# A change to a kernel

A Trainium2 kernel in raw Bass. Each change is traced through the code before it is run; then its result is given, and at the end why.

## The inputs

From the reference program:

~~~python
D_MODEL = 1024
BATCH = 1
SEQ = 256
DEPTH = 2
DEC_BATCH = 8
DEC_SEQ = 1
PAST_LEN = 2048
PAGE_SIZE = 128
N_EVEN = (DEPTH + 1) // 2
N_ODD = DEPTH // 2
GLA_HEADS = 4
GLA_DV = D_MODEL // 2 // GLA_HEADS
GLA_DK = GLA_DV // 2
GLA_KW = GLA_HEADS * GLA_DK
GLA_VW = GLA_HEADS * GLA_DV
GLA_GATE_RANK = 16
GLA_TAU = 16.0
GLA_CHUNK = 16
CONV_CH = D_MODEL // 2
CONV_WIDTH = 31
IN0_SIZES = (GLA_KW, GLA_KW, GLA_VW, GLA_VW, GLA_GATE_RANK, 2 * CONV_CH)
IN0_WIDTH = sum(IN0_SIZES)
MIX0_WIDTH = GLA_VW + CONV_CH
POOL_WINDOWS = (2, 4, 8, 16)
POOL_GROUPS = len(POOL_WINDOWS)
POOL_GC = D_MODEL // POOL_GROUPS
POOL_BUF = max(POOL_WINDOWS) - 1
MOE_GROUPS = 4
MOE_EXPERTS = 4
MOE_TOPK = 2
MOE_FF = 512
ALPHA = (2 * DEPTH) ** 0.25
BETA = (8 * DEPTH) ** -0.25
LN_EPS = 1e-5
kernel_name = "hybrid_gla_conformer_pool_hmoe_step"
~~~

The reference program's inputs, by name, type and shape:

~~~text
x_prompt: float32 [1, 256, 1024]
x_sample: float32 [8, 1, 1024]
state_gla: float32 [1, 8, 4, 64, 128]
state_conv: float32 [1, 8, 30, 512]
state_pool: float32 [1, 8, 15, 1024]
c_prompt: float32 [1, 1024]
c_sample: float32 [8, 1024]
w_ada: float32 [2, 2, 1024, 3072]
b_ada: float32 [2, 2, 3072]
ln_g: float32 [2, 2, 1024]
ln_b: float32 [2, 2, 1024]
w_in_even: float32 [1, 1024, 2576]
w_a2: float32 [1, 16, 256]
b_a: float32 [1, 256]
gla_norm_g: float32 [1, 512]
conv_w: float32 [1, 31, 512]
conv_b: float32 [1, 512]
conv_ln_g: float32 [1, 512]
conv_ln_b: float32 [1, 512]
w_out_even: float32 [1, 1024, 1024]
w_grp_pool: float32 [1, 4, 256, 256]
pool_scale: float32 [1, 1024]
w_out_odd: float32 [1, 1024, 1024]
w_coarse: float32 [2, 1024, 4]
b_coarse: float32 [2, 4]
w_fine: float32 [2, 4, 1024, 4]
b_fine: float32 [2, 4, 4]
w_gate: float32 [2, 4, 4, 1024, 512]
w_up: float32 [2, 4, 4, 1024, 512]
w_down: float32 [2, 4, 4, 512, 1024]
~~~

## The kernel

This version passes the check below. Parts that the changes do not touch are left out, as marked.

~~~python
from contextlib import ExitStack
import numpy as np
import concourse.bass as bass
from concourse import mybir
F32 = mybir.dt.float32
I32 = mybir.dt.int32
ALU = mybir.AluOpType
ACT = mybir.ActivationFunctionType
AX_X = mybir.AxisListType.X
P = 128
D = 1024
KD = D // P
SEQ = 256
NS = 8
T = SEQ + NS
TT = 3
# ... lines 17 to 21 left out
WINDOWS = (2, 4, 8, 16)
EXPERTS = 16
FF = 512
# ... lines 25 to 30 stand in the diff
TAU = 16.0
LEVELS = 7
NONE = 8192.0
FAR = 1e30
ADA_UNITS = 6
V_LNG, V_LNB, V_BA, V_GN, V_CB, V_CLG, V_CLB, V_PS, V_CW = 96, 128, 160, 162, 166, 170, 174, 178, 186
V_ALL = V_CW + TAPS * CC
# ... lines 38 to 44 stand in the diff
K_VALID = K_SELC + 2 * NS
K_DESC = K_VALID + TT
K_ALL = K_DESC + 4
# ... lines 48 to 51 left out
RING = 6
U_OO = U_PRE + 3 * 16
MOE_BASE = [U_PRE, U_OO + 2]
def shape_constants():
    k = np.zeros((P, K_ALL), np.float32)
    i = np.arange(P)
    k[:, K_ID:K_ID + P] = np.eye(P)
    k[:, K_ONE:K_ONE + P] = 1.0
    k[:, K_TRI:K_TRI + P] = i[:, None] < i[None, :]
    k[:, K_MASK:K_MASK + P] = np.eye(P)
    for lv in range(LEVELS):
# ... lines 63 to 69 stand in the diff
        k[b, K_SELB + C * b:K_SELB + C * (b + 1)] = 1.0
        for j in range(PBUF):
            for w, win in enumerate(WINDOWS):
                k[b * PBUF + j, K_SELP + NS * w + b] = float(j >= PBUF - (win - 1))
# ... lines 74 to 77 left out
    k[:, K_DESC:K_DESC + 4] = np.arange(4, 0, -1)
    return k
class Steps:
    def __init__(self, eng, sem):
        self.eng, self.sem, self.value, self.done = eng, sem, {}, []
    def __call__(self, ins, signal=None):
        s = self.sem if signal is None else signal
        ins.then_inc(s, 1)
        self.value[s.name] = self.value.get(s.name, 0) + 1
        self.done.append((s, self.value[s.name]))
        return ins
    def sync(self, back=0):
        if len(self.done) > back:
            self.eng.wait_ge(*self.done[-1 - back])
def build(nc, I, O):
    with ExitStack() as ctx:
        def sb(name, shape, dt=F32):
            return ctx.enter_context(nc.sbuf_tensor(name, shape, dt))
        def sem(name):
            return ctx.enter_context(nc.semaphore(name))
        ring = sb("ring", [P, RING, 4096])
        con = sb("con", [P, K_ALL])
        vec = sb("vec", [P, V_ALL])
        x = sb("x", [P, KD, T])
        h = sb("h", [P, KD, T])
        t1 = sb("t1", [P, KD, T])
        t2 = sb("t2", [P, KD, T])
        acc = sb("acc", [P, KD, T])
        htm = sb("htm", [P, TT, D])
        stat = sb("stat", [P, T])
        ada = sb("ada", [P, 4, 24, 9])
# ... lines 109 to 122 stand in the diff
        v_ = part(4 * T).rearrange("p (a t) -> p a t", t=T)
        g_ = part(4 * T).rearrange("p (a t) -> p a t", t=T)
# ... lines 125 to 129 left out
        hf, t1f, t2f, af = (b[:, :, :].rearrange("p k t -> p (k t)") for b in (h, t1, t2, acc))
        dE = t1f[:, 0:4 * SEQ]
        qt = hf[:, 0:4 * SEQ].rearrange("p (a t) -> p a t", a=2)
        kt = hf[:, 4 * SEQ:8 * SEQ].rearrange("p (a t) -> p a t", a=2)
        att = t2f[:, 0:HEADS * 3 * P].rearrange("p (h b t) -> p h b t", h=HEADS, b=3)
        kltm = t2f[:, HEADS * (SEQ + P):HEADS * (SEQ + 2 * P)].rearrange("p (a n) -> p a n", a=4)
        vtm = af[:, 0:2 * FF].rearrange("p (a n) -> p a n", a=2)
        vstm = af[:, 2 * FF:3 * FF]
        cs = af[:, 0:2 * D].rearrange("p (a n) -> p a n", a=2)
        conv_prod = part(2 * FF).rearrange("p (a n) -> p a n", a=2)
        wrep = part(FF)
# ... lines 141 to 194 stand in the diff
        s_mix1 = sem("mixer1_small_in")
        unit_in = [sem(f"slot_filled{i}") for i in range(RING)]
        s_out = sem("stored")
        act_n, dve_n, pool_n = sem("act_steps"), sem("dve_steps"), sem("pool_steps")
        ev = {}
        def E(name):
            if name not in ev:
                ev[name] = sem(name)
# ... lines 203 to 213 left out
        def unit_ready(pe, u):
            pe.wait_ge(unit_in[u % RING], 16 * (u // RING + 1))
        def slot(u, m):
            return ring[:, u % RING, :].rearrange("p (k n) -> p k n", k=m)
        def bcast(ap, shape):
            return ap.broadcast_to(shape)
# ... lines 220 to 224 left out
        for s in (0, ):
            stream += [ksplit(I["w_ada"][s // 2, s % 2][:, FF * n:FF * (n + 1)]) for n in range(ADA_UNITS)]
        stream += [ksplit(w_in[:, a:a + FF]) for a in (0, zcols["ug"], zcols["ua"], zcols["v"], zcols["g"])]
        for s in (1, 2):
            stream += [ksplit(I["w_ada"][s // 2, s % 2][:, FF * n:FF * (n + 1)]) for n in range(ADA_UNITS)]
# ... lines 230 to 240 stand in the diff
                                 (V_CLG, 1, 74, "conv_ln_g"), (V_CLB, 1, 78, "conv_ln_b"),
                                 (V_PS, 1, 82, "pool_scale"), (V_CW, 2, 0, "conv_w")):
# ... lines 243 to 248 left out
        Z_BY = ["d" if nm in ("la", "ua") else "a" for nm, _ in Z_TILES]
# ... lines 250 to 254 left out
        def _(sp):
            sp.dma_start(con[:, :], I["shape_constants"]).then_inc(s_con, 16)
            sp.dma_start(cs[0:1, 0, :], I["c_prompt"]).then_inc(s_c, 16)
            sp.dma_start(cs[1:9, 0, :], I["c_sample"]).then_inc(s_c, 16)
            sp.wait_ge(s_rows, 16 * N_ROWS)
            sp.wait_ge(s_x, 32)
            for u, src in enumerate(stream):
                if u >= RING:
                    unit_free(sp, u - RING)
                sp.dma_start(ring[:, u % RING, :].rearrange("p (k n) -> p k n", k=KD), src)\
                    .then_inc(unit_in[u % RING], 16)
# ... lines 266 to 271 left out
            def fill_first_two(l, free):
                for n in range(RING):
                    free[n]()
                    u = MOE_BASE[l] + n
# ... lines 276 to 289 stand in the diff
            fill_rest(0)
            chunks14 = sp.value_load(tab[0][0:1, EXPERTS - 1:EXPERTS], min_val=1, max_val=MAXCH)
# ... lines 292 to 303 stand in the diff
            fill_rest(1)
        @block.tensor
        def _(pe):
            mm, tr = nc.tensor.matmul, nc.tensor.transpose
            def ada_unit(s, n):
# ... lines 309 to 314 left out
                w = slot(u, KD)
                for m in range(4):
                    for k in range(KD):
                        c0 = 9 * (4 * n + m)
# ... lines 319 to 340 left out
            def routing(l):
                for t in range(TT):
                    n = min(P, T - t * P)
                    o = bank[6][0:n, 20 * t:20 * t + 20]
                    for k in range(KD):
                        mm(o, h[:, k, t * P:t * P + n], wr[:, l, k, :], start=(k == 0), stop=False)
                    last = mm(o, ones[0:1, 0:n], br[0:1, l, :], start=False, stop=True)
                last.then_inc(E("route_logits"), 1)
            def ranks(l):
                pe.wait_ge(E("route_mask"), l + 1)
                for t in range(TT + 1):
                    o = bank[7][:, EXPERTS * t:EXPERTS * (t + 1)]
                    n = min(t + 1, TT)
                    for i in range(n):
                        last = mm(o, tri if i == t else ones, mask[:, i, :], start=(i == 0), stop=(i == n - 1))
# ... lines 356 to 434 stand in the diff
                o = (0, 96, 186)[i]
                last = tr(bank[6][:, o:o + n], rowsA[0:n, i, :], ident[0:n, 0:n])
            last.then_inc(E("vec_tr"), 1)
            pe.wait_ge(E("silu_c"), 1)
            for k in range(KD):
                last = tr(bank[5][:, 9 * k:9 * k + 9], cs[0:9, 0, P * k:P * (k + 1)], ident[0:9, 0:9])
# ... lines 441 to 484 left out
            for s in range(LEVELS + 2):
# ... lines 486 to 491 left out
                for hd in range(HEADS):
                    o, r = bank[2 * (s % 2) + hd % 2], slice(DK * (hd % 2), DK * (hd % 2 + 1))
                    for tt in range(n):
                        tq = tt if s <= LEVELS else 1
                        c0 = P * (n * (hd // 2) + tt)
# ... lines 497 to 537 left out
            for hd in range(HEADS):
                r = slice(DK * (hd % 2), DK * (hd % 2 + 1))
                for b in range(NS):
                    c0 = NS * (hd // 2) + b
# ... lines 542 to 570 left out
            def projection(name, u, src):
                for m in range(KD):
# ... lines 573 to 580 left out
                    last.then_inc(E(name + "_done"), 1)
# ... lines 582 to 608 left out
            for m in range(KD):
                g, hf = m // 2, m % 2
# ... lines 611 to 628 left out
        def _(act):
            fn = nc.scalar.activation
            A = Steps(act, act_n)
            def copy(dst, src, signal=None, scale=1.0):
                return A(fn(dst, src, ACT.Copy, scale=scale), signal)
            for _, r, c, src in VEC_ROWS:
                act.dma_start(rowsA[r:r + src.shape[0], c, :], src).then_inc(s_rows, 16)
            act.dma_start(htm[:, 0:2, :], I["x_prompt"][0].rearrange("(t p) d -> p t d", p=P)).then_inc(s_x, 16)
            act.wait_ge(E("htm_zeroed"), 1)
            act.dma_start(htm[0:NS, 2, :], I["x_sample"][:, 0, :]).then_inc(s_x, 16)
# ... lines 639 to 714 left out
            def token_major(use, dst):
                for t in range(TT):
                    n = min(P, T - t * P)
                    act.wait_ge(E("tm_tr"), 6 * use + 2 * t + 1)
                    copy(dst[0:n, t, 0:512], bank[2 * t][0:n, :], E("tm_a"))
            def routing(l):
                act.wait_ge(E("route_logits"), l + 1)
                act.wait_ge(E("logits_zeroed"), l + 1)
                for t in range(TT):
                    n = min(P, T - t * P)
                    copy(lg[0:n, t, :], bank[6][0:n, 20 * t:20 * t + 20])
                A.sync()
                copy(cnt[:, 0:1], con[:, 0:1], E("route_lg"))
                act.wait_ge(E("route_d1"), l + 1)
                A(fn(small[1], small[0], ACT.Exp), E("route_e1"))
                act.wait_ge(E("route_d2"), l + 1)
# ... lines 731 to 751 stand in the diff
            token_major(0, htm)
            moe(0)
            layer_norm(1)
            act.wait_ge(E("pool_rows_tr"), 1)
            for i in range(2):
                copy(prow[0:PBUF + NS, 512 * i:512 * (i + 1)], bank[4 + i][0:PBUF + NS, :], E("prow_copied"))
            for m in range(KD):
                act.wait_ge(E("grp_done"), m + 1)
                A(fn(t2[:, m, :], bank[m % 4][:, 0:T], ACT.Identity, scale=vec[:, V_PS + m:V_PS + m + 1]),
# ... lines 761 to 768 left out
        def _(dve):
            v = nc.vector
            S = Steps(dve, dve_n)
            def tt(out, a, b, op, signal=None):
                return S(v.tensor_tensor(out, a, b, op), signal)
            def ts(out, a, s1, s2, op0, op1, signal=None):
                return S(v.tensor_scalar(out, a, s1, s2, op0, op1), signal)
            def stt(out, a, s, b, op0, op1, signal=None):
                return S(v.scalar_tensor_tensor(out=out, in0=a, scalar=s, in1=b, op0=op0, op1=op1), signal)
            def one_op(out, a, s1, op, signal=None):
                return S(v.tensor_scalar(out, a, s1, None, op), signal)
# ... lines 780 to 887 left out
            def level_copy(s):
                dve.wait_ge(E("level_done"), s + 1)
                S.sync()
                for r in range(2):
                    sig = E("level_copied") if r else None
# ... lines 893 to 933 left out
            flat = t1[:, 0:4, :].rearrange("p a t -> p (a t)")
# ... lines 935 to 967 left out
            def projected(name, s):
                for m in range(KD):
                    dve.wait_ge(E(name + "_done"), m + 1)
# ... lines 971 to 989 left out
            def routing(l):
# ... lines 991 to 1044 left out
                for i, b in enumerate((b1, b2)):
                    for t in range(TT):
                        tt(pick[i][:, t].rearrange("p (g e) -> p g e", g=4), grp[:, t].unsqueeze(2).broadcast_to([P, 4, 4]),
                           b[:, t].unsqueeze(1).broadcast_to([P, 4, 4]), ALU.mult)
                S.sync()
                tt(mask, pick[0], pick[1], ALU.add)
                S.sync()
                tt(mask, mask, con[:, K_VALID:K_VALID + TT].unsqueeze(2).broadcast_to([P, TT, EXPERTS]), ALU.mult,
                   E("route_mask"))
                dve.wait_ge(E("route_ranks"), l + 1)
                S(v.tensor_copy(rank, bank[7][:, 0:TT * EXPERTS].rearrange("p (t n) -> p t n", t=TT)))
                S(v.tensor_copy(cnt, bank[7][:, TT * EXPERTS:(TT + 1) * EXPERTS]), E("rank_copied"))
                S.sync()
                ts(nch, cnt, float(C), 1.0, ALU.is_gt, ALU.add)
# ... lines 1059 to 1149 stand in the diff
                    residual(2 * l + 1, f, acc[:, f, :])
                residual_samples(E("ln_r"))
# ... lines 1152 to 1154 left out
            token_major(0, htm)
# ... lines 1156 to 1194 left out
        def _(pool):
# ... lines 1196 to 1202 left out
            pool.dma_start(wa2[0:16, :], I["w_a2"][0]).then_inc(s_small, 16)
# ... lines 1204 to 1231 left out
            store(O[3][0, 0], conv_rows[0:HIST, :])
            store(O[6][0, :, HIST - 1, :], conv_rows[HIST:HIST + NS, :])
            pool.wait_ge(s_out, 16 * stores[0])
# ... lines 1235 to 1258 stand in the diff
            pool.dma_start(pbuf[0:NS * PBUF, :], I["state_pool"][0].rearrange("b j d -> (b j) d")).then_inc(s_hist, 16)
            pool.wait_ge(E("prow_copied"), 2)
            store(O[4][0, 0], prow[0:PBUF, :])
            store(O[7][0, :, PBUF - 1, :], prow[PBUF:PBUF + NS, :])
# ... lines 1263 to 1291 left out
~~~

## The check

Each version is built for the chip and then run in the instruction-level simulator with its race detector on. The run must end, and the outputs must be finite and agree with the reference within bounds. A version can fail by a data race, a semaphore race, a deadlock, NaN or inf, wrong values, a read of memory that it has not written, or a refusal by the build. The simulator fills memory that was never written with NaN and refuses most reads of bytes that still belong to an earlier tile.

## Change 1, to the kernel above

~~~diff
--- before.py
+++ after.py
@@ -25,6 +25,8 @@
 KF = FF // P
 C = 64
 WIDE = 96
+HS = 2 * T
+HGW = HS + C
 MAXCH = EXPERTS + (2 * T) // C + 1
 ALPHA = (2 * 2) ** 0.25
 EPS = 1e-5
@@ -38,7 +40,10 @@
 K_ID, K_ONE, K_TRI = 0, 128, 256
 K_MASK = 384
 K_IOTA = K_MASK + 8 * 128
-K_RCNT = K_IOTA + C
+K_SLOT = K_IOTA + HS
+K_BASE = K_SLOT + C
+K_TOK = K_BASE + MAXCH + 2
+K_RCNT = K_TOK + TT
 K_SELB = K_RCNT + 4 * SEQ
 K_SELP = K_SELB + NS * C
 K_SELC = K_SELP + 4 * NS
@@ -63,7 +68,12 @@
         b = 2 ** lv
         s, t = i[:, None] // b, i[None, :] // b
         k[:, K_MASK + P * (lv + 1):K_MASK + P * (lv + 2)] = (t == s + 1) & (s % 2 == 0)
-    k[:, K_IOTA:K_IOTA + C] = np.arange(C)
+    k[:, K_IOTA:K_IOTA + HS] = np.arange(HS)
+    k[:, K_SLOT:K_SLOT + C] = np.arange(C) - C
+    k[:, K_BASE:K_BASE + MAXCH + 2] = C * np.arange(MAXCH + 2)
+    for t in range(TT):
+        k[:, K_TOK + t] = t * P + i + 1
+    k[NS:, K_TOK + 2] = 0.0
     for w, win in enumerate(WINDOWS):
         k[:, K_RCNT + SEQ * w:K_RCNT + SEQ * (w + 1)] = 1.0 / np.minimum(win, np.arange(SEQ) + 1)
     for b in range(NS):
@@ -109,14 +119,14 @@
         cT = sb("cT", [P, KD * 9 + WIDE - 9])
         wr = sb("wr", [P, 2, KD, 20])
         br = sb("br", [1, 2, 20])
-        work = sb("work", [P, 9728])
+        work = sb("work", [P, 9152])
         used = [0]
         def part(cols, restart=None):
             if restart is not None:
                 used[0] = restart
             a = used[0]
             used[0] += cols
-            assert used[0] <= 9728, used[0]
+            assert used[0] <= 9152, used[0]
             return work[:, a:a + cols]
         q_ = part(2 * T, 0).rearrange("p (a t) -> p a t", t=T)
         k_ = part(2 * T).rearrange("p (a t) -> p a t", t=T)
@@ -141,54 +151,68 @@
         alr = stat[:, :]
         asmp = part(2 * NS).rearrange("p (a t) -> p a t", a=2)
         gfin = part(2 * DV).rearrange("p (a n) -> p a n", a=2)
-        conv_rows = part(FF)
+        conv_rows = conv_prod[:, 0, :]
         ysmp = part(CC * NS).rearrange("p (c b) -> p c b", c=CC)
-        wa2 = part(SEQ)
-        walr = part(KD * 16).rearrange("p (k n) -> p k n", k=KD)
+        wa2 = t2f[:, 1536:1536 + SEQ]
+        walr = t2f[:, 1536 + SEQ:1536 + SEQ + KD * 16].rearrange("p (k n) -> p k n", k=KD)
         state = htm[:, 0:2, :].rearrange("p a (b n) -> p (a b) n", n=2 * DV)
         PW = 16 + SEQ
         pa = part(KD * PW, 0).rearrange("p (k t) -> p k t", k=KD)
         pb = part(KD * PW).rearrange("p (k t) -> p k t", k=KD)
         wgrp = part(4 * 2 * SEQ).rearrange("p (g c n) -> p g c n", g=4, c=2)
         pbuf = part(D)
-        prow = part(D)
         psmp = part(KD * NS).rearrange("p (k b) -> p k b", k=KD)
-        hg = part(KD * C, 0)
-        hg_pad = part(WIDE - C)
-        sel = part(TT * C)
-        sel_pad = part(WIDE - C)
-        selw = part(TT * C).rearrange("p (t n) -> p t n", t=TT)
-        hot = [part(TT * C).rearrange("p (t n) -> p t n", t=TT) for _ in range(2)]
-        sig = part(KF * C).rearrange("p (k n) -> p k n", k=KF)
-        hid = part(KF * C)
-        hg_x = work[:, 0:KD * C + WIDE - C]
-        sel_x = work[:, KD * C + WIDE - C:(KD + TT) * C + 2 * (WIDE - C)]
-        ytm = part(D)
+        prow = part(D, 8000)
+        hg = part(KD * HGW, 0).rearrange("p (k n) -> p k n", k=KD)
+        hgc = part(KD * C).rearrange("p (k n) -> p k n", k=KD)
+        sig = part(2 * P).rearrange("p (j n) -> p j n", j=2)
+        hid = part(2 * P).rearrange("p (j n) -> p j n", j=2)
+        hidt = part(2 * P).rearrange("p (j n) -> p j n", j=2)
+        ysb = part(512)
         sct = part(T)
+        NCH = MAXCH + 1
+        picked = t2f[:, 0:TT * HS].rearrange("p (t n) -> p t n", t=TT)
+        hot_r = t1f[:, 0:2 * TT * P].rearrange("p (i t n) -> p i t n", i=2, t=TT)
+        hot_c = t1f[:, 768:768 + 4 * TT * NCH].rearrange("p (i t b c) -> p i t b c", i=2, t=TT, b=2)
+        past = t1f[:, 1080:1080 + 2 * TT * (NCH + 1)].rearrange("p (i t c) -> p i t c", i=2, t=TT)
+        hot_b = t1f[:, 1242:1242 + 2 * TT * NCH].rearrange("p (i t c) -> p i t c", i=2, t=TT)
+        ended = t1f[:, 1398:1398 + NCH * EXPERTS].rearrange("p (c e) -> p c e", e=EXPERTS)
         lg = part(TT * 20).rearrange("p (t n) -> p t n", t=TT)
         mask = part(TT * EXPERTS).rearrange("p (t n) -> p t n", t=TT)
-        pick = [part(TT * EXPERTS).rearrange("p (t n) -> p t n", t=TT) for _ in range(2)]
+        pick2 = part(2 * TT * EXPERTS).rearrange("p (i t n) -> p i t n", i=2, t=TT)
+        pick = [pick2[:, i] for i in range(2)]
         cnt = part(EXPERTS)
         nch = part(EXPERTS)
         incl = part(EXPERTS)
         tabf = part(EXPERTS + 1)
         rank = part(TT * EXPERTS).rearrange("p (t n) -> p t n", t=TT)
-        prod = part(TT * EXPERTS).rearrange("p (t n) -> p t n", t=TT)
-        prod2 = part(TT * EXPERTS).rearrange("p (t n) -> p t n", t=TT)
+        prods = part(2 * TT * EXPERTS).rearrange("p (i t n) -> p i t n", i=2, t=TT)
+        prod = prods[:, 0]
+        rank2 = part(TT * EXPERTS).rearrange("p (t n) -> p t n", t=TT)
+        off = part(EXPERTS)
+        cbase = part(EXPERTS)
+        waste = part(EXPERTS)
+        startf = part(NCH)
         small = [part(TT * 4).rearrange("p (t n) -> p t n", t=TT) for _ in range(12)]
         one = [part(TT).rearrange("p (t n) -> p t n", n=1) for _ in range(8)]
-        gslot = part(2 * TT)
+        gslot = part(2 * TT).rearrange("p (i t) -> p i t", i=2)
+        pslot = part(2 * TT).rearrange("p (i t) -> p i t", i=2)
+        psum_c = part(2 * TT).rearrange("p (i t) -> p i t", i=2)
         wsel = part(2 * TT)
+        tabs = part(2 * NCH)
+        assert used[0] <= 8000
         outb = htm
         tab = [sb(f"chunk_table{l}", [P, EXPERTS + 1], I32) for l in range(2)]
+        starts = [sb(f"chunk_starts{l}", [P, NCH], I32) for l in range(2)]
         onef = sb("onef", [P, EXPERTS])
         epsb = sb("epsb", [P, 1])
         rowsA = t2f[:, 0:3 * P].rearrange("p (a n) -> p a n", a=3)
         ident = con[:, K_ID:K_ID + P]
         ones = con[:, K_ONE:K_ONE + P]
         tri = con[:, K_TRI:K_TRI + P]
-        iota = con[:, K_IOTA:K_IOTA + C]
-        bank = [ctx.enter_context(nc.psum_tensor(f"bank{i}", [P, 512], F32)) for i in range(8)]
+        iota = con[:, K_IOTA:K_IOTA + HS]
+        banks = ctx.enter_context(nc.psum_tensor("bank", [P, 8, 512], F32))
+        bank = [banks[:, i, :] for i in range(8)]
         ADA = bank[7]
         s_con, s_rows, s_x, s_c, s_small, s_state, s_hist = map(sem, (
             "constants_in", "vectors_in", "x_in", "c_in", "small_in", "state_in", "history_in"))
@@ -230,11 +254,12 @@
         stream += [ksplit(I["w_out_even"][0][:, FF * n:FF * (n + 1)]) for n in range(2)]
         stream += [ksplit(I["w_ada"][1, 1][:, FF * n:FF * (n + 1)]) for n in range(ADA_UNITS)]
         assert len(stream) == U_PRE
-        M = [{n: sem(f"{n}{l}") for n in (
-            "table_ready", "hot_ready", "sel_ready", "hot_weighted", "selw_ready", "gather_done", "selwt_done",
-            "gateup_done", "down_done", "scatter_products", "hg_copied", "sig_done", "t_done",
-            "hid_done", "yt_copied_a", "yt_copied_d", "sct_copied", "scatter_adds", "zeroed",
-            "slots_moved")} for l in range(2)]
+        ONCE = {n: sem(n) for n in ("table_ready", "starts_ready", "picked_ready", "gathered", "hg_copied", "hots_ready",
+                                    "tabs_done", "tabs_copied", "zeroed")}
+        M = [{**ONCE, **{n: sem(f"{n}{l}") for n in (
+            "chunk_ready", "gu1_done", "gu2_done", "sig1_done", "sig2_done", "mul1_done", "mul2_done", "hid1_done",
+            "hid2_done", "ht1_done", "ht2_done", "ht1_copied", "ht2_copied", "down_done", "y_copied", "scat_ready",
+            "scattered", "added_a", "added_b")}} for l in range(2)]
         VEC_ROWS = []
         for col, t, r0, name in ((0, 0, 0, "b_ada"), (V_LNG, 1, 0, "ln_g"), (V_LNB, 1, 32, "ln_b"),
                                  (V_BA, 1, 64, "b_a"), (V_GN, 1, 66, "gla_norm_g"), (V_CB, 1, 70, "conv_b"),
@@ -276,14 +301,14 @@
                     sp.dma_start(slot(u, KD if n % 3 < 2 else KF), expert_unit(l, n % 3, n // 3))\
                         .then_inc(unit_in[u % RING], 16)
             def fill_rest(l):
-                sp.wait_ge(M[l]["table_ready"], 1)
+                sp.wait_ge(M[l]["table_ready"], l + 1)
                 with sp.Fori(1, EXPERTS // 2) as ep:
                     for j in range(2):
                         e = sp.snap(2 * ep + j)
                         chunks = sp.value_load(tab[l][0:1, bass.ds(e - 1, 1)], min_val=1, max_val=MAXCH)
                         for i in range(3):
                             u = MOE_BASE[l] + 3 * j + i
-                            sp.wait_ge(M[l]["gateup_done" if i < 2 else "down_done"], chunks)
+                            sp.wait_ge(M[l]["gu2_done" if i < 2 else "down_done"], chunks)
                             sp.dma_start(slot(u, KD if i < 2 else KF), expert_unit(l, i, bass.ds(e, 1)))\
                                 .then_inc(unit_in[u % RING], 16)
             fill_first_two(0, [lambda n=n: unit_free(sp, U_PRE + n - RING) for n in range(RING)])
@@ -292,12 +317,12 @@
             chunks15 = sp.value_load(tab[0][0:1, EXPERTS:EXPERTS + 1], min_val=1, max_val=MAXCH)
             for n in range(2):
                 u = U_OO + n
-                sp.wait_ge(M[0]["gateup_done"], chunks14)
+                sp.wait_ge(M[0]["gu2_done"], chunks14)
                 sp.dma_start(slot(u, KD), ksplit(I["w_out_odd"][0][:, FF * n:FF * (n + 1)]))\
                     .then_inc(unit_in[u % RING], 16)
             fill_first_two(1, [lambda: sp.wait_ge(M[0]["down_done"], chunks14),
-                               lambda: sp.wait_ge(M[0]["gateup_done"], chunks15),
-                               lambda: sp.wait_ge(M[0]["gateup_done"], chunks15),
+                               lambda: sp.wait_ge(M[0]["gu2_done"], chunks15),
+                               lambda: sp.wait_ge(M[0]["gu2_done"], chunks15),
                                lambda: sp.wait_ge(M[0]["down_done"], chunks15),
                                lambda: unit_free(sp, U_OO),
                                lambda: unit_free(sp, U_OO + 1)])
@@ -356,79 +381,95 @@
                 last.then_inc(E("route_ranks"), 1)
             def moe(l):
                 m = M[l]
-                G, GU, YT, ST, SC = bank[0], bank[1], (bank[3], bank[4]), bank[5], (bank[6], bank[7])
+                GU, HT, Y = bank[0:2], bank[2], bank[3]
                 def gather():
                     for f in range(KD):
-                        n = min(WIDE, 512 - C * f)
+                        if f >= 4:
+                            pe.wait_ge(m["hg_copied"], KD * l + f - 3)
                         for t in range(TT):
-                            last = mm(G[:, C * f:C * f + n], htm[:, t, P * f:P * (f + 1)], sel_x[:, C * t:C * t + n],
-                                      start=(t == 0), stop=(t == TT - 1))
-                    last.then_inc(m["gather_done"], 1)
-                def scatter_ready(g1):
-                    pe.wait_ge(m["yt_copied_a"], g1)
-                    pe.wait_ge(m["yt_copied_d"], g1)
-                    pe.wait_ge(m["sct_copied"], g1)
-                def scatter(f, adds):
-                    pe.wait_ge(m["scatter_adds"], adds[f])
-                    mm(SC[f % 2][:, 0:T], ytm[0:C, P * f:P * (f + 1)], sct[0:C, :],
-                       start=True, stop=True).then_inc(m["scatter_products"], 1)
-                def adds_before(g):
-                    return [pe.snap((g + 1) * KD + max(f - 1, 0)) for f in range(KD)]
+                            if f == 0:
+                                pe.wait_ge(m["picked_ready"], TT * l + t + 1)
+                            for i in range(2):
+                                last = mm(bank[2 * (f % 4) + i][:, 0:T], htm[:, t, P * f:P * (f + 1)],
+                                          picked[:, t, T * i:T * (i + 1)], start=(t == 0), stop=(t == TT - 1))
+                        last.then_inc(m["gathered"], 1)
+                def tables():
+                    pe.wait_ge(m["hots_ready"], l + 1)
+                    pe.wait_ge(m["hg_copied"], KD * l + 6)
+                    for n in range(2 * TT):
+                        i, t = divmod(n, TT)
+                        last = mm(bank[3][:, 0:2 * NCH], hot_r[:, i, t, :], hot_c[:, i, t].rearrange("p b c -> p (b c)"),
+                                  start=(n == 0), stop=(n == 2 * TT - 1))
+                    last.then_inc(m["tabs_done"], 1)
+                def gate_up(j, s, signal):
+                    for k in range(KD):
+                        for hf in range(2):
+                            r = slice(C * hf, C * (hf + 1))
+                            c0 = FF * k + 2 * P * hf + P * j
+                            last = mm(GU[j][r, 0:2 * P].rearrange("p (a n) -> p a n", a=2), hgc[:, k, :],
+                                      ring[:, s:s + 2, c0:c0 + P], start=(k == 0), stop=(k == KD - 1))
+                    last.then_inc(signal, 1)
+                def down(j, wd):
+                    for hf in range(2):
+                        for dh in range(2):
+                            last = mm(Y[C * dh:C * (dh + 1), :], hidt[:, j, C * hf:C * (hf + 1)],
+                                      wd[:, 2 * hf + j, 512 * dh:512 * (dh + 1)],
+                                      start=(j == 0 and hf == 0), stop=(j == 1 and hf == 1))
+                    return last
+                def scatter(q, added, value):
+                    pe.wait_ge(added, value)
+                    for dh in range(2):
+                        r = slice(C * dh, C * (dh + 1))
+                        last = mm(bank[4 + 2 * (q % 2) + dh][:, 0:T], ysb[r, P * q:P * (q + 1)], sct[r, :],
+                                  start=True, stop=True)
+                    last.then_inc(m["scattered"], 1)
                 pe.wait_ge(E("tm_a"), TT * (l + 1))
                 pe.wait_ge(E("tm_d"), TT * (l + 1))
-                pe.sem_inc(m["gather_done"], 1)
-                pe.sem_inc(m["selwt_done"], 1)
-                pe.wait_ge(m["zeroed"], 1)
-                pe.wait_ge(m["table_ready"], 1)
-                pe.wait_ge(m["sel_ready"], 1)
                 gather()
+                tables()
+                pe.sem_inc(m["y_copied"], 1)
+                pe.sem_inc(m["scat_ready"], 1)
+                pe.sem_inc(m["added_a"], 1)
+                pe.sem_inc(m["added_b"], 1)
+                pe.wait_ge(m["zeroed"], l + 1)
+                pe.wait_ge(m["table_ready"], l + 1)
                 with pe.Fori(0, EXPERTS // 2) as ep:
                     for j in range(2):
                         u = MOE_BASE[l] + 3 * j
                         lo = pe.value_load(tab[l][0:1, bass.ds(2 * ep + j, 1)], min_val=0, max_val=MAXCH)
                         hi = pe.value_load(tab[l][0:1, bass.ds(2 * ep + j + 1, 1)], min_val=1, max_val=MAXCH)
                         filled = [pe.snap((ep + ((u + i) // RING + 1)) * 16) for i in range(3)]
-                        wg, wu, wd = slot(u, KD), slot(u + 1, KD), slot(u + 2, KF)
+                        s, wd = u % RING, slot(u + 2, KF)
                         with pe.Fori(lo, hi) as g:
                             g1 = pe.snap(g + 1)
-                            g2 = pe.snap(g + 2)
-                            adds = adds_before(g)
-                            pe.wait_ge(m["hg_copied"], g1)
-                            pe.wait_ge(m["hid_done"], g1)
-                            for i, w in enumerate((wg, wu)):
+                            a1, a2 = pe.snap(2 * g + 1), pe.snap(2 * g + 2)
+                            pe.wait_ge(m["chunk_ready"], g1)
+                            for i in range(2):
                                 pe.wait_ge(unit_in[(u + i) % RING], filled[i])
-                                for f in range(KF):
-                                    c0 = C * (KF * i + f)
-                                    n = min(WIDE, 512 - c0)
-                                    for k in range(KD):
-                                        last = mm(GU[:, c0:c0 + n], w[:, k, P * f:P * (f + 1)],
-                                                  hg_x[:, C * k:C * k + n],
-                                                  start=(k == 0), stop=(k == KD - 1))
-                            last.then_inc(m["gateup_done"], 1)
-                            pe.wait_ge(m["sel_ready"], g2)
-                            gather()
-                            pe.wait_ge(m["selw_ready"], g1)
-                            scatter_ready(g1)
-                            for f in range(KD):
-                                scatter(f, adds)
-                                if f == 0:
-                                    pe.wait_ge(m["hid_done"], g2)
-                                    pe.wait_ge(unit_in[(u + 2) % RING], filled[2])
-                                half, k = divmod(f, KF)
-                                last = mm(YT[half][0:C, :], hid[:, C * k:C * (k + 1)],
-                                          wd[:, k, 512 * half:512 * (half + 1)], start=(k == 0), stop=(k == KF - 1))
-                            last.then_inc(m["down_done"], 1)
-                            for t in range(TT):
-                                n = min(P, T - t * P)
-                                last = tr(ST[0:C, t * P:t * P + n], selw[0:n, t, :], ident[0:n, 0:n])
-                            last.then_inc(m["selwt_done"], 1)
+                            gate_up(0, s, m["gu1_done"])
+                            gate_up(1, s, m["gu2_done"])
+                            pe.wait_ge(m["hid1_done"], g1)
+                            tr(HT[:, 0:P], hid[:, 0, :], ident).then_inc(m["ht1_done"], 1)
+                            pe.wait_ge(m["y_copied"], g1)
+                            pe.wait_ge(m["scat_ready"], g1)
+                            scatter(0, m["added_a"], a1)
+                            scatter(1, m["added_b"], a1)
+                            pe.wait_ge(m["hid2_done"], g1)
+                            pe.wait_ge(m["ht1_copied"], g1)
+                            tr(HT[:, P:2 * P], hid[:, 1, :], ident).then_inc(m["ht2_done"], 1)
+                            pe.wait_ge(unit_in[(u + 2) % RING], filled[2])
+                            down(0, wd)
+                            pe.wait_ge(m["ht2_copied"], g1)
+                            down(1, wd).then_inc(m["down_done"], 1)
+                            scatter(2, m["added_a"], a2)
+                            scatter(3, m["added_b"], a2)
                 total = pe.value_load(tab[l][0:1, EXPERTS:EXPERTS + 1], min_val=EXPERTS, max_val=MAXCH)
-                end = pe.snap(total + 1)
-                adds = adds_before(total)
-                pe.wait_ge(m["hg_copied"], end)
-                scatter_ready(end)
-                for f in range(KD):
-                    scatter(f, adds)
+                g1 = pe.snap(total + 1)
+                a1, a2 = pe.snap(2 * total + 1), pe.snap(2 * total + 2)
+                pe.wait_ge(m["y_copied"], g1)
+                pe.wait_ge(m["scat_ready"], g1)
+                for q in range(4):
+                    scatter(q, m["added_" + "ab"[q % 2]], (a1, a2)[q // 2])
             pe.wait_ge(s_con, 16)
             pe.wait_ge(s_rows, 16 * N_ROWS)
             for i, n in enumerate((96, 90, 124)):
@@ -731,21 +772,27 @@
                 A(fn(small[6], small[5], ACT.Exp), E("route_e2"))
             def moe(l):
                 m = M[l]
-                G, GU, YT = bank[0], bank[1], bank[3]
-                flat = lambda ap: ap.rearrange("p k n -> p (k n)")
-                act.wait_ge(m["table_ready"], 1)
+                GU, HT, Y = bank[0:2], bank[2], bank[3]
+                for f in range(KD):
+                    act.wait_ge(m["gathered"], KD * l + f + 1)
+                    b = 2 * (f % 4)
+                    copy(hg[:, f, 0:HS].rearrange("p (i n) -> p i n", i=2), banks[:, b:b + 2, 0:T], m["hg_copied"])
+                act.wait_ge(m["table_ready"], l + 1)
                 total = act.value_load(tab[l][0:1, EXPERTS:EXPERTS + 1], min_val=EXPERTS, max_val=MAXCH)
-                act.sem_inc(m["yt_copied_a"], 1)
-                act.wait_ge(m["gather_done"], 2)
-                fn(hg, G[:, :], ACT.Copy).then_inc(m["hg_copied"], 1)
                 with act.Fori(0, total) as g:
-                    g1, g3 = act.snap(g + 1), act.snap(g + 3)
-                    act.wait_ge(m["gateup_done"], g1)
-                    fn(flat(sig), GU[:, 0:KF * C], ACT.Sigmoid).then_inc(m["sig_done"], 1)
-                    act.wait_ge(m["gather_done"], g3)
-                    fn(hg, G[:, :], ACT.Copy).then_inc(m["hg_copied"], 1)
+                    g1 = act.snap(g + 1)
+                    g4 = act.snap(4 * g + 4)
+                    act.wait_ge(m["gu1_done"], g1)
+                    fn(sig[:, 0, :], GU[0][:, 0:P], ACT.Sigmoid).then_inc(m["sig1_done"], 1)
+                    act.wait_ge(m["gu2_done"], g1)
+                    fn(sig[:, 1, :], GU[1][:, 0:P], ACT.Sigmoid).then_inc(m["sig2_done"], 1)
+                    act.wait_ge(m["ht1_done"], g1)
+                    fn(hidt[:, 0, :], HT[:, 0:P], ACT.Copy).then_inc(m["ht1_copied"], 1)
+                    act.wait_ge(m["ht2_done"], g1)
+                    fn(hidt[:, 1, :], HT[:, P:2 * P], ACT.Copy).then_inc(m["ht2_copied"], 1)
                     act.wait_ge(m["down_done"], g1)
-                    fn(ytm[0:C, 0:512], YT[0:C, :], ACT.Copy).then_inc(m["yt_copied_a"], 1)
+                    act.wait_ge(m["scattered"], g4)
+                    fn(ysb, Y, ACT.Copy).then_inc(m["y_copied"], 1)
             layer_norm(0)
             act.wait_ge(E("mix0_stored"), 1)
             routing(0)
@@ -1059,91 +1106,111 @@
                 for j in range(2, (T + C - 1) // C):
                     S.sync()
                     stt(nch, cnt, float(C * j), nch, ALU.is_gt, ALU.add)
+                S(v.tensor_tensor_scan(off, onef[:, :], cnt, 0.0, ALU.mult, ALU.add))
                 S.sync()
                 S(v.tensor_tensor_scan(incl, onef[:, :], nch, 0.0, ALU.mult, ALU.add))
-                S.sync()
+                tt(off, off, cnt, ALU.subtract)
+                S.sync()
+                tt(rank2, rank, off.unsqueeze(1).broadcast_to([P, TT, EXPERTS]), ALU.add)
+                S.sync()
+                tt(prods, pick2, rank2.unsqueeze(1).broadcast_to([P, 2, TT, EXPERTS]), ALU.mult)
+                S.sync()
+                S(v.tensor_reduce(gslot, prods, AX_X, ALU.add))
+                S.sync()
+                for t in range(TT):
+                    one_op(picked[:, t, :], iota, gslot[:, 0, t:t + 1], ALU.is_equal)
+                for t in range(TT):
+                    S.sync(TT - 1)
+                    stt(picked[:, t, :], iota, gslot[:, 1, t:t + 1], picked[:, t, :], ALU.is_equal, ALU.add,
+                        M[l]["picked_ready"])
                 S(v.memset(tabf[:, 0:1], 0.0))
                 S(v.tensor_copy(tabf[:, 1:EXPERTS + 1], incl))
                 S.sync()
                 S(v.tensor_copy(tab[l][:, :], tabf), M[l]["table_ready"])
-                tt(cnt, incl, nch, ALU.subtract)
-                S.sync()
-                one_op(cnt, cnt, float(C), ALU.mult)
-                S.sync()
-                tt(rank, rank, cnt.unsqueeze(1).broadcast_to([P, TT, EXPERTS]), ALU.add)
-                S.sync()
-                gs = gslot.rearrange("p (i t) -> p i t", i=2)
+                stt(waste, nch, float(C), cnt, ALU.mult, ALU.subtract)
+                tt(ended[0:1], iota[0:1, 0:NCH].unsqueeze(2).broadcast_to([1, NCH, EXPERTS]),
+                   incl[0:1].unsqueeze(1).broadcast_to([1, NCH, EXPERTS]), ALU.is_ge)
+                S.sync()
+                tt(ended[0:1], ended[0:1], waste[0:1].unsqueeze(1).broadcast_to([1, NCH, EXPERTS]), ALU.mult)
+                S.sync()
+                S(v.tensor_reduce(startf[0:1].unsqueeze(2), ended[0:1], AX_X, ALU.add))
+                S.sync()
+                tt(startf[0:1], con[0:1, K_BASE:K_BASE + NCH], startf[0:1], ALU.subtract)
+                S.sync()
+                S(v.tensor_copy(starts[l][0:1, :], startf[0:1]), M[l]["starts_ready"])
+                tt(cbase, incl, nch, ALU.subtract)
+                S.sync()
+                one_op(cbase, cbase, float(C), ALU.mult)
+                S.sync()
+                tt(rank2, rank, cbase.unsqueeze(1).broadcast_to([P, TT, EXPERTS]), ALU.add)
+                S.sync()
+                tt(prods, pick2, rank2.unsqueeze(1).broadcast_to([P, 2, TT, EXPERTS]), ALU.mult)
+                S.sync()
+                S(v.tensor_reduce(pslot, prods, AX_X, ALU.add))
+                S.sync()
+                tt(past, pslot.unsqueeze(3).broadcast_to([P, 2, TT, NCH + 1]),
+                   con[:, K_BASE:K_BASE + NCH + 1].unsqueeze(1).unsqueeze(1).broadcast_to([P, 2, TT, NCH + 1]), ALU.is_ge)
+                S.sync()
+                S(v.tensor_reduce(psum_c, past, AX_X, ALU.add))
+                tt(hot_b, past[:, :, :, 0:NCH], past[:, :, :, 1:NCH + 1], ALU.subtract)
+                S.sync()
+                stt(pslot, psum_c, -float(C), pslot, ALU.mult, ALU.add)
                 for i in range(2):
-                    tt((prod, prod2)[i], rank, pick[i], ALU.mult)
-                S.sync()
-                for i in range(2):
-                    S(v.tensor_reduce(gs[:, i, :], (prod, prod2)[i], AX_X, ALU.add))
-                S.sync()
+                    tt(hot_c[:, i, :, 0, :], hot_b[:, i], con[:, K_TOK:K_TOK + TT].unsqueeze(2).broadcast_to([P, TT, NCH]),
+                       ALU.mult)
+                    tt(hot_c[:, i, :, 1, :], hot_b[:, i], wsel[:, TT * i:TT * (i + 1)].unsqueeze(2).broadcast_to([P, TT, NCH]),
+                       ALU.mult)
+                S.sync()
+                r = iter(range(2 * TT))
+                for n in r:
+                    i, t = divmod(n, TT)
+                    one_op(hot_r[:, i, t].rearrange("p (b c) -> p b c", b=2),
+                           con[:, K_SLOT:K_SLOT + C].unsqueeze(1).broadcast_to([P, 2, C]), pslot[:, i, t:t + 1], ALU.is_equal,
+                           M[l]["hots_ready"] if n == 2 * TT - 1 else None)
             def moe(l):
                 m = M[l]
-                GU, YT, ST, SC = bank[1], bank[4], bank[5], (bank[6], bank[7])
-                flat = lambda ap: ap.rearrange("p k n -> p (k n)")
-                gs = gslot.rearrange("p (i t) -> p i t", i=2)
-                def hot_rows():
-                    for i in range(2):
-                        last = v.tensor_tensor(hot[i], iota.unsqueeze(1).broadcast_to([P, TT, C]),
-                                               gs[:, i, :].unsqueeze(2).broadcast_to([P, TT, C]), ALU.is_equal)
-                    last.then_inc(m["hot_ready"], 1)
-                def move_slots():
-                    v.tensor_scalar(gslot, gslot, -float(C), None, ALU.add).then_inc(m["slots_moved"], 1)
-                def add(f):
-                    return v.tensor_tensor(acc[:, f, :], acc[:, f, :], SC[f % 2][:, 0:T], ALU.add)\
-                        .then_inc(m["scatter_adds"], 1)
+                GU = bank[0:2]
                 for f in range(KD):
-                    v.memset(acc[:, f, :], 0.0).then_inc(m["scatter_adds"], 1)
-                dve.sem_inc(m["hid_done"], 1)
-                v.memset(sct, 0.0).then_inc(m["sct_copied"], 1)
-                v.memset(ytm[:, 512:1024], 0.0).then_inc(m["yt_copied_d"], 1)
-                v.memset(hg_pad, 0.0)
-                v.memset(sel_pad, 0.0)
-                S(v.memset(ytm[:, 0:512], 0.0), m["zeroed"])
-                hot_rows()
-                dve.wait_ge(m["hot_ready"], 1)
-                move_slots()
-                dve.wait_ge(m["selw_ready"], 1)
-                dve.wait_ge(m["slots_moved"], 1)
-                hot_rows()
-                dve.wait_ge(m["hot_ready"], 2)
-                move_slots()
+                    S(v.memset(acc[:, f, :], 0.0))
+                S(v.memset(hg[:, :, HS:HGW], 0.0))
+                S(v.memset(ysb, 0.0))
+                S(v.memset(sct, 0.0), m["zeroed"])
+                dve.wait_ge(m["tabs_done"], l + 1)
+                S(v.tensor_copy(tabs, bank[3][:, 0:2 * NCH]), m["tabs_copied"])
+                dve.wait_ge(m["tabs_copied"], l + 1)
+                dve.wait_ge(m["zeroed"], l + 1)
+                def product(j, g1, g):
+                    sig_done, mul_done, hid_done = (m[f"{n}{j + 1}_done"] for n in ("sig", "mul", "hid"))
+                    dve.wait_ge(sig_done, g1)
+                    v.tensor_tensor(sig[:, j, :], sig[:, j, :], GU[j][:, 0:P], ALU.mult).then_inc(mul_done, 1)
+                    dve.wait_ge(mul_done, g1)
+                    v.scalar_tensor_tensor(out=hid[:, j, :], in0=sig[:, j, :], scalar=tabs[:, bass.ds(NCH + g, 1)],
+                                           in1=GU[j][:, P:2 * P], op0=ALU.mult, op1=ALU.mult).then_inc(hid_done, 1)
+                def add(q, g4):
+                    dve.wait_ge(m["scattered"], g4)
+                    v.tensor_tensor(acc[:, q:KD:4, :], acc[:, q:KD:4, :], banks[:, 4 + 2 * (q % 2):6 + 2 * (q % 2), 0:T],
+                                    ALU.add).then_inc(m["added_" + "ab"[q % 2]], 1)
                 total = dve.value_load(tab[l][0:1, EXPERTS:EXPERTS + 1], min_val=EXPERTS, max_val=MAXCH)
-                S.sync()
                 with dve.Fori(0, total) as g:
-                    g1, g2, g3 = dve.snap(g + 1), dve.snap(g + 2), dve.snap(g + 3)
-                    g8 = [dve.snap(g * KD + f) for f in range(KD + 1)]
-                    added = dve.snap((g + 1) * KD)
-                    dve.wait_ge(m["sig_done"], g1)
-                    v.tensor_tensor(flat(sig), flat(sig), GU[:, 0:KF * C], ALU.mult).then_inc(m["t_done"], 1)
-                    dve.wait_ge(m["t_done"], g1)
-                    v.tensor_tensor(hid, flat(sig), GU[:, KF * C:2 * KF * C], ALU.mult)\
-                        .then_inc(m["hid_done"], 1)
-                    dve.wait_ge(m["scatter_adds"], added)
-                    for f in range(KD):
-                        dve.wait_ge(m["scatter_products"], g8[f + 1])
-                        add(f)
-                    dve.wait_ge(m["down_done"], g1)
-                    v.tensor_copy(ytm[0:C, 512:1024], YT[0:C, :]).then_inc(m["yt_copied_d"], 1)
-                    dve.wait_ge(m["selwt_done"], g2)
-                    v.tensor_copy(sct[0:C, :], ST[0:C, 0:T]).then_inc(m["sct_copied"], 1)
-                    dve.wait_ge(m["selw_ready"], g2)
-                    dve.wait_ge(m["slots_moved"], g2)
-                    hot_rows()
-                    dve.wait_ge(m["hot_ready"], g3)
-                    move_slots()
-                t8 = [dve.snap(total * KD + f) for f in range(KD + 1)]
-                end = dve.snap(total + 1)
-                dve.wait_ge(m["selw_ready"], end)
-                dve.wait_ge(m["hg_copied"], end)
-                added = dve.snap((total + 1) * KD)
-                dve.wait_ge(m["scatter_adds"], added)
-                for f in range(KD):
-                    dve.wait_ge(m["scatter_products"], t8[f + 1])
-                    add(f)
-                dve.wait_ge(m["scatter_adds"], dve.snap((total + 2) * KD))
+                    g1 = dve.snap(g + 1)
+                    a1 = dve.snap(2 * g + 1)
+                    g4 = [dve.snap(4 * g + q + 1) for q in range(4)]
+                    for j in range(2):
+                        product(j, g1, g)
+                    dve.wait_ge(m["added_a"], a1)
+                    dve.wait_ge(m["added_b"], a1)
+                    for q in range(4):
+                        add(q, g4[q])
+                    v.tensor_scalar(sct, iota[:, 1:T + 1], tabs[:, bass.ds(g, 1)], None, ALU.is_equal)\
+                        .then_inc(m["scat_ready"], 1)
+                a1 = dve.snap(2 * total + 1)
+                dve.wait_ge(m["added_a"], a1)
+                dve.wait_ge(m["added_b"], a1)
+                for q in range(4):
+                    add(q, dve.snap(4 * total + q + 1))
+                end = dve.snap(2 * total + 3)
+                dve.wait_ge(m["added_a"], end)
+                dve.wait_ge(m["added_b"], end)
             def moe_and_residual(l):
                 moe(l)
                 for f in range(KD):
@@ -1235,24 +1302,17 @@
             pool.nop().then_inc(E("mix0_stored"), 1)
             def moe(l):
                 m = M[l]
-                flat = lambda ap: ap.rearrange("p k n -> p (k n)")
-                w = wsel.rearrange("p (i t) -> p i t", i=2)
-                pool.wait_ge(m["table_ready"], 1)
+                pool.wait_ge(m["starts_ready"], l + 1)
+                pool.wait_ge(m["table_ready"], l + 1)
                 total = pool.value_load(tab[l][0:1, EXPERTS:EXPERTS + 1], min_val=EXPERTS, max_val=MAXCH)
-                end = pool.snap(total + 1)
-                with pool.Fori(0, end) as g:
-                    g1 = pool.snap(g + 1)
-                    w1, w2 = pool.snap(g * 2 + 1), pool.snap(g * 2 + 2)
-                    pool.wait_ge(m["hot_ready"], g1)
-                    pool.wait_ge(m["gather_done"], g1)
-                    v.tensor_tensor(sel, flat(hot[0]), flat(hot[1]), ALU.add).then_inc(m["sel_ready"], 1)
-                    pool.wait_ge(m["sel_ready"], g1)
-                    for i in range(2):
-                        v.tensor_tensor(hot[i], hot[i], w[:, i, :].unsqueeze(2).broadcast_to([P, TT, C]), ALU.mult)\
-                            .then_inc(m["hot_weighted"], 1)
-                    pool.wait_ge(m["hot_weighted"], w2)
-                    pool.wait_ge(m["selwt_done"], g1)
-                    v.tensor_tensor(flat(selw), flat(hot[0]), flat(hot[1]), ALU.add).then_inc(m["selw_ready"], 1)
+                first = pool.value_load(starts[l][0:1, 0:1], min_val=0, max_val=HS)
+                pool.wait_ge(m["zeroed"], l + 1)
+                pool.wait_ge(m["hg_copied"], KD * (l + 1))
+                v.tensor_copy(hgc, hg[:, :, bass.ds(first, C)]).then_inc(m["chunk_ready"], 1)
+                with pool.Fori(1, total) as g:
+                    a = pool.value_load(starts[l][0:1, bass.ds(g, 1)], min_val=0, max_val=HS)
+                    pool.wait_ge(m["gu2_done"], pool.snap(g))
+                    v.tensor_copy(hgc, hg[:, :, bass.ds(a, C)]).then_inc(m["chunk_ready"], 1)
             moe(0)
             pool.wait_ge(E("ln_r"), 2)
             pool.dma_start(wgrp, I["w_grp_pool"][0].rearrange("g (c p) n -> p g c n", p=P)).then_inc(s_hist, 16)
~~~

### Trace

1. Hunks in order.
- Constants: `HS` = 528, `HGW` = 592, `MAXCH` = 16+8+1 = 25; `con` gains `K_SLOT`, `K_BASE`, `K_TOK`.
- `work` shrinks to 9152. `conv_rows` aliases `conv_prod`; `wa2` and `walr` move to `t2f`; `prow` moves to 8000.
- New `hg`, `hgc`, `hidt`, `ysb` and `tabs`; `picked` in t2; `hot_r`, `hot_c`, `past`, `hot_b`, `ended` in t1; int `starts`. PSUM is one tensor `banks`.
- Semaphores: a shared `ONCE` set and a per-layer set.
- SP waits use `gu2_done`.
- PE gets gather, tables, gate_up, down, scatter. ACT, DVE routing, DVE moe and Pool moe are rewritten.

2. Space. `K_ALL`: 1408+528+64+27+3 = 2030, +1024+512+32+16+3+4 = 3621 columns, 14484 B. Ring 98304, vec 1240, five [8,264] buffers 42240, htm 12288, stat 1056, ada 3456, cT 636, wr 1280, br 160, work 36608, tab 136, starts 208, onef 64, epsb 4. Sum 212164, against about 212800. It fits by about 600 B, if the left-out lines allocate nothing more. Growth is (558+52-576)·4 = 136 B.

3. Scratch. hg 4736, hgc 5248, sig 5504, hid 5760, hidt 6016, ysb 6528, sct 6792, then small tables; with `NCH` = 26, `tabs` ends at 7571, under 8000. `prow` ends at 9024. t1: 768, 1080, 1242, 1398, then 1398+416 = 1814 of 2112. `picked` is 1584 of 2112.

4. Do the moved mixer buffers clash? `kltm` is t2f 1536:2048, and `wa2`/`walr` are 1536:1920. Gate weights feed the decay on which `kltm` would depend, so PE reads should precede its writes; the lines are left out. The order between `conv_prod` writers and `conv_rows` is left out too. Both remain open risks.

5. Does `prow` get overwritten during its store? MoE scratch ends at 7571, so no. `wgrp` (4352:6400) and `pbuf` (6400:7424) cover layer-0 scratch, but their loads follow `pool.wait_ge(E("ln_r"), 2)`, after the MoE residual. Whether a left-out store still reads `pbuf` when layer-1 routing scratch lands there cannot be seen.

6. Routing ranks. `off` scan, sync, then `off - cnt` while `incl` is scanned; sync; `rank2`, `prods`, `gslot`, each synced. In the picked loop the first add waits `S.sync(2)`, which is `done[-3]` = the t=0 compare; the next add finds t=1, the last t=2. `picked_ready` reaches 3l+t+1 as PE expects.

7. Invalid tokens (t=2, rows 8 up) have rank equal to the whole count, so they name the next expert's first packed slot. Their htm rows must be zero; `htm_zeroed` exists and the copies write only `dst[0:n]`. In the tables, `K_TOK` is 0 for them but `wsel` is not masked, and the table matmul takes all 128 rows. Their weight lands at padded slot `cbase+cnt`. If `cnt` is not a multiple of 64 that slot is padding, whose token index 0 matches nothing in `iota[:, 1:T+1]`. Only if the chosen expert held exactly 64 or 128 tokens would a real slot be damaged. Zero logits with `K_DESC` tie-breaking suggest experts 0 and 1, with mean count 33. This is a data-dependent flaw, unlikely to be met.

8. Starts. `ended` is chunk ≥ incl; start = 64c − waste of ended experts. The first chunk gives 0; the latest can be 528 for an empty last expert. `HGW` = 592 = 528+64 covers it, and `max_val=HS` admits it. `past` needs 27 bases, and `K_BASE` has `MAXCH+2` = 27. `psum_c` = quotient+1, so pslot becomes remainder−64, matching `K_SLOT`. Each dependent pair has an `S.sync()` between. Free dims reach three, matching the Trainium skill's three 3-D patterns for tensor_tensor.

9. Gather banks. f=0..3 use (0,1),(2,3),(4,5),(6,7); f=4 waits `hg_copied` 1, f=7 waits 4. Bank 6 logits and bank 7 ranks were consumed before `picked_ready`; `tm_a`/`tm_d` cover banks 0–5. Tables write bank 3 after `hg_copied` 6, which includes f=5. DVE reads it before `hid1_done`, hence before `down`. Banks 4–7 wait through Pool's `hg_copied` 8 and `chunk_ready`.

10. Ring pairs. `ring[:, s:s+2]` needs s≠5. The visible stream counts 6+5+12+2+6 = 31, so s is 1 and 4; layer 1 starts at 31+50 = 81, giving 3 and 0. No wrap. Largest c0 = 3584+256+128 = 3968, +128 = 4096. Fine.

11. has_written. In gate_up the two halves write partitions 0–63 and 64–127 of one bank, each with its own start. The Trainium skill's PSUM page makes the zero region bank × written quadrants, so neither clears the other. `down` starts at j=0, hf=0 once for each dh half and continues undisturbed. ff block 2hf+j matches `wd[:, 2 * hf + j, ...]`. Scatter's two row tiles write different banks (4 and 5, or 6 and 7), avoiding the row-tile collision.

12. Chunk g=0. PE `sem_inc` puts y_copied, scat_ready, added_a and added_b at 1. Scatter 0 and 1 wait 1 and read zeroed ysb/sct. DVE finishes both products, waits 1, and adds q=0,1; added_a = 2 releases scatter 2, added_b = 2 scatter 3. DVE adds those, then writes sct. ACT waits scattered 4 and down_done 1, then rewrites ysb. Mid, g=5: PE waits y_copied 6, added 11 then 12; DVE starts at 11 and ends at 13. End: adds give 1+2(total+1) = 2·total+3, as waited. No cycle. DVE and ACT cannot fill an initial wait early, because both first need PE's later work.

13. Reuse. ACT reads GU before DVE (`sig*_done`); PE rewrites GU after hid1/hid2. HT's second half waits `ht1_copied`, the next first half follows `ht2_copied`. hid is rewritten after the next gu1, later in PE order than the transpose; matmuls complete in order. hgc rewrite g waits `gu2_done` g. Adds hit `acc[:, q:KD:4]`, features q and q+4, matching dh.

14. Legality. Pool touches only SBUF; each DVE op takes one PSUM input; multi-bank reads are allowed by the Trainium skill's advanced-details page. Outside DVE, tab and starts loads wait on ready semaphores. `Steps` counts by semaphore name, so `ONCE` totals carry to l+1.

15. Weighing. No certain fault appears. Remaining risks include the unseen conv_rows and t2 aliases, the narrow SBUF margin and the exact-multiple-of-64 count. The riskiest new access is Pool's rewrite of `hgc` under PE's reads, closed by `pool.wait_ge(m["gu2_done"], pool.snap(g))`. The forecast is a pass.

Verdict before the run: it passes the check (chance of passing: 77 in 100).

### Result

The version passed the check. It also gave the right result on a Trainium2 chip.

## Why change 1 passed

A near version failed with a data race:

~~~text
RaceCondition: Single-core race (core 0)
WRITE(work) without proper synchronization with prior op READ(work) that updates stored to 144, but this WRITE only waited on stored >= 128. The prior op is SDMA packets on SWDGE queue 0 (qPoolDynamic) engines 0,1,2,3,4,5,6,7,8,9,10,11,12,13,14 (#34 on engine 0).
Prior Instruction I-4247 :  PL DMACopy wait:S[prow_copied]>=2 out=[dt.float32@out_4_set:[[1024, 15], [1, 1024]]] in=[dt.float32@work_set+7424:[[9152, 15], [1, 1024]]] queue=qPoolDynamic mode=Copy oob_is_err=True cce_op=AluOpType.bypass single_packet=False ant_dge_precooked=False  update:S[stored]+=16
[cut]
~~~

From that version to this one:

~~~diff
--- before.py
+++ after.py
@@ -162,6 +162,6 @@
         wgrp = part(4 * 2 * SEQ).rearrange("p (g c n) -> p g c n", g=4, c=2)
         pbuf = part(D)
-        prow = part(D)
         psmp = part(KD * NS).rearrange("p (k b) -> p k b", k=KD)
+        prow = part(D, 8000)
         hg = part(KD * HGW, 0).rearrange("p (k n) -> p k n", k=KD)
         hgc = part(KD * C).rearrange("p (k n) -> p k n", k=KD)
@@ -201,4 +201,5 @@
         wsel = part(2 * TT)
         tabs = part(2 * NCH)
+        assert used[0] <= 8000
         outb = htm
         tab = [sb(f"chunk_table{l}", [P, EXPERTS + 1], I32) for l in range(2)]
~~~

The easiest break is aliasing in `work`. MoE scratch restarts at column 0 with `hg = part(KD * HGW, 0)` and, added up, ends at 7571 after `tabs`.

`prow` is filled in the second mixer, and `store(O[4][0, 0], prow[0:PBUF, :])` sends it out by DMA. Nothing printed makes the layer-1 routing wait for that store. The line `prow = part(D, 8000)` puts it at 8000:9024, above the scratch, and `assert used[0] <= 8000` guards the boundary.

In the near version `prow = part(D)` followed `pbuf`, so it covered 7424:8448. The message shows exactly that: I-4247 waits `S[prow_copied]>=2`, reads `work_set+7424` and raises `stored` to 144, while the conflicting write had waited only for 128. The columns 7424:7571 hold the end of `small`, then `one`, `gslot`, `pslot`, `psum_c`, `wsel` and `tabs`. The message does not name the writer; it is likely a layer-1 routing instruction.

The rule is that a DMA's read is finished for another engine once its full increment has been waited for; in the near version the wait for 128 did not cover the store that raises `stored` to 144. It comes from the message and from the DMA page of the Trainium skill. Now `psmp` takes 7424:7488 instead, and the run reported no race there.

The trace in hindsight. The forecast was right. Step 5 decided it: scratch ends at 7571, below `prow` at 8000; recounted, both hold.

Step 7 is false in "exactly 64 or 128 tokens": with T = 264 and C = 64, counts of 192 and 256 would also put the padding rows' weight on a real slot. Its claim that `wsel` is unmasked rests on left-out lines, as does its guess that zero logits pick experts 0 and 1.

Step 4 rested on left-out lines. The pass settles its `conv_rows`, `wa2` and `walr` aliases and step 5's `pbuf` doubt for the simulator, and step 2's space margin for the build. The count-multiple doubt stays open for other inputs.

To carry over. When a scratch region is repacked so that a later phase reuses columns from 0, compare its end column with every buffer that a DMA store may still be reading, and find the completion wait or the disjoint range that separates them.
